# A change to a kernel

A Trainium2 kernel in Tile for eight cores. Each change is traced through the code before it is run; then its result is given, and at the end why.

## The inputs

From the reference program:

~~~python
D_MODEL = 1024
BATCH = 1
SEQ = 256
DEPTH = 1
D_MIX = D_MODEL
D_SSM = D_MIX // 2
D_ATTN = D_MIX - D_SSM
SSM_GROUP = 16
N_SSM_GROUPS = D_SSM // SSM_GROUP
SSM_STATE = 64
DT_MIN = 1e-3
DT_MAX = 1e-1
HEAD_DIM = 64
N_HEADS = D_ATTN // HEAD_DIM
MOBA_BLOCK = 256
MOBA_TOPK = 3
Q_CHUNK = 16
D_FF = -(-8 * D_MODEL // (3 * 256)) * 256
RMS_EPS = 1e-6
kernel_name = "hybrid_s5_moba_block"
_first_inputs = setup_float32
_narrow_inputs = setup_float32
~~~

The reference program's inputs, by name, type and shape, before any split over the cores:

~~~text
x: bfloat16 [1, 256, 1024]
g_pre_mix: bfloat16 [1, 1024]
w_in: bfloat16 [1, 1024, 2048]
ssm_a_re: bfloat16 [1, 32, 64]
ssm_a_im: bfloat16 [1, 32, 64]
ssm_log_dt: bfloat16 [1, 32]
ssm_b_re: bfloat16 [1, 32, 64, 16]
ssm_b_im: bfloat16 [1, 32, 64, 16]
ssm_c_re: bfloat16 [1, 32, 16, 64]
ssm_c_im: bfloat16 [1, 32, 16, 64]
ssm_d: bfloat16 [1, 32, 16]
w_glu: bfloat16 [1, 512, 512]
b_glu: bfloat16 [1, 512]
g_ssm_out: bfloat16 [1, 512]
g_attn_out: bfloat16 [1, 512]
w_out: bfloat16 [1, 1024, 1024]
g_post_mix: bfloat16 [1, 1024]
g_pre_ffn: bfloat16 [1, 1024]
w_gate: bfloat16 [1, 1024, 2816]
w_up: bfloat16 [1, 1024, 2816]
w_down: bfloat16 [1, 2816, 1024]
g_post_ffn: bfloat16 [1, 1024]
~~~

## The kernel

This version passes the check below. Lines that stand in the diff are not repeated here, as marked.

~~~python
# ... lines 1 to 4 stand in the diff
OP = mybir.AluOpType
AX = mybir.AxisListType
BF = mybir.dt.bfloat16
F32 = mybir.dt.float32
def input_shard_spec():
    a = ("core_a", "core_b", "hbm")
    spec = {n: (None, a, None) for n in ("ssm_a_re", "ssm_a_im", "ssm_d")}
    spec["ssm_log_dt"] = (None, a)
    for n in ("ssm_b_re", "ssm_b_im", "ssm_c_re", "ssm_c_im"):
        spec[n] = (None, a, None, None)
    spec["w_gate"] = (None, None, a)
    spec["w_up"] = (None, None, a)
    spec["w_down"] = (None, a, None)
    return spec
def kernel(tc, ins, outs):
    nc = tc.nc
    out = outs[0]
    V, S, P, T = nc.vector, nc.scalar, nc.gpsimd, nc.tensor
    EPS = 1e-6
    G8 = [list(range(8))]
    with (
        tc.sbuf_pool(name="sb", bufs=1) as sb,
        tc.psum_pool(name="ps", bufs=8) as pp,
    ):
        def psum(name, dt=F32):
            n = 512 if dt == F32 else 1024
            return pp.tile([128, n], dt, name=name, tag="bank")
        def tile(shape, dt, name):
            return sb.tile(shape, dt, name=name)
        YS = tile([128, 4, 32], BF, "YS")
        YA = tile([128, 4, 32], BF, "YA")
# ... lines 36 to 41 stand in the diff
        ar4 = tile([4, 2, 128], BF, "ar4")
        ar = tile([128, 2, 4], F32, "ar")
        ldt = tile([128, 4], BF, "ldt")
        BA = tile([128, 4, 16], BF, "BA")
        BB = tile([128, 4, 16], BF, "BB")
        gpre = tile([128, 8], BF, "gpre")
        cc = tile([64, 2, 128], BF, "cc")
        dsk = tile([64, 1], BF, "dsk")
        wgl = tile([128, 4, 512], BF, "wgl")
        wo = tile([128, 8, 1024], BF, "wo")
        bgl = tile([128, 512], BF, "bgl")
        gsa = tile([128, 2, 4], BF, "gsa")
        xo = tile([128, 256], BF, "xo")
        gpm = tile([128, 256], BF, "gpm")
        gffn = tile([128, 4, 2], BF, "gffn")
        wg = tile([128, 4, 704], BF, "wg")
# ... lines 58 to 110 stand in the diff
        V.memset(epst[:], EPS)
        onesf = tile([128, 128], F32, "onesf")
        V.memset(onesf[:], 1.0)
        onesb = tile([128, 32], BF, "onesb")
        V.memset(onesb[:], 1.0)
        iz = tile([64, 192], BF, "iz")
        V.memset(iz[:], 0.0)
        HX = tile([128, 7, 4, 16], BF, "HX")
        V.memset(HX[:, 4:7], 0.0)
        VZ1 = tile([128, 4, 4, 64], BF, "VZ1")
        V.memset(VZ1[:], 0.0)
        mgn = tile([128, 5, 4], F32, "mgn")
        V.memset(mgn[:, 4, :], 1.0)
# ... lines 124 to 129 stand in the diff
        rbp = psum("rbp")
        qp = psum("qp")
        vp = psum("vp")
        def heat(dst, n):
            for _ in range(n):
                T.matmul(dst[:, 0:512], lhsT=wj[:, 0:128], rhs=wj[:], start=True, stop=True, skip_group_check=True)
        ss = tile([128, 2], F32, "ss")
# ... lines 137 to 224 stand in the diff
        D = tile([128, 2, 16], F32, "D")
        Lf = L[:].rearrange("p a n g -> p a (n g)")
        V.tensor_tensor(D[:], Lf[:, :, 0:16], Lf[:, :, 4:20], OP.subtract)
        FA = tile([128, 2, 4, 4], F32, "FA")
        FB = tile([128, 2, 4, 4], F32, "FB")
        Dv = D[:].rearrange("p a (n g) -> p (a n) g", g=4)
        V.tensor_tensor(FA[:].rearrange("p a n g -> p (a n) g"), Dv, pa[:, 0].unsqueeze(1).broadcast_to([128, 8, 4]), OP.mult)
        V.tensor_tensor(FB[:].rearrange("p a n g -> p (a n) g"), Dv, pa[:, 1].unsqueeze(1).broadcast_to([128, 8, 4]), OP.mult)
        fr = tile([128, 4, 4], F32, "fr")
        fi = tile([128, 4, 4], F32, "fi")
        V.tensor_tensor(fr[:], FA[:, 0], FB[:, 1], OP.add)
        V.tensor_tensor(fi[:], FA[:, 1], FB[:, 0], OP.subtract)
        def co(c):
# ... lines 238 to 261 stand in the diff
                for l in range(2):
                    tau = 2 * h + l
                    for k in ks:
                        T.matmul(up[64 * l : 64 * l + 64, h * 64 : h * 64 + 64], lhsT=win[:, 4 * k, :],
                                 rhs=xT[:, k, tau * 64 : tau * 64 + 64], start=(k == 0 and h == 0), stop=(k == 7), skip_group_check=True)
            if q == 1:
                for h in range(2):
                    T.matmul(rbp[:, h * 128 : h * 128 + 128], lhsT=onesf[:], rhs=dg[:, h, :], start=True, stop=True)
            for k in ks:
                T.matmul(qp[:, 0:256], lhsT=win[:, 4 * k + 1 : 4 * k + 3, :].rearrange("p f c -> p (f c)"),
                         rhs=xT[:, k, :], start=(k == 0), stop=(k == 7), skip_group_check=True)
            for h in range(2):
# ... lines 274 to 280 stand in the diff
        W = tile([128, 2, 128], BF, "W")
        rb = tile([128, 4, 64], F32, "rb")
        S.copy(rb[:].rearrange("p t c -> p (t c)"), rbp[:, 0:256])
        S.copy(W[:].rearrange("p h m -> p (h m)"), wps[:, 0:256])
        Us = tile([128, 2, 64], BF, "Us")
        for l in range(2):
            sl = slice(64 * l, 64 * l + 64)
            V.tensor_tensor(Us[sl], up[sl, 0:128].rearrange("p (h c) -> p h c", h=2),
# ... lines 289 to 311 stand in the diff
            T.matmul(ep[:, 0:256], lhsT=W[:, h, :], rhs=UEf[h], start=(h == 0), stop=(h == 1), skip_group_check=True)
# ... lines 313 to 318 stand in the diff
                i0 = (3 - tau) + 2 * h
                own = tau // 2 == h
                if i0 + 2 <= 7:
                    T.matmul(o, lhsT=HXf[:, i0 * 64 : i0 * 64 + 128], rhs=CN, start=True, stop=not own, skip_group_check=True)
                if own:
                    l = tau % 2
                    T.matmul(o, lhsT=iz[:, 64 * (1 - l) : 64 * (1 - l) + 128], rhs=dD[:], start=False, stop=True, skip_group_check=True)
        m1 = tile([128, 256], F32, "m1")
        m2 = tile([128, 256], F32, "m2")
        mm = tile([128, 256], F32, "mm")
# ... lines 329 to 360 stand in the diff
            for h in range(2):
                T.matmul(yp[0:64, o : o + 64], lhsT=TT[:, h, tau, :], rhs=Us[:, h, :],
                         start=(tau == 0 and h == 0), stop=False, skip_group_check=True)
        for w_ in (wc, wn):
            for tau in range(4):
                o = tau * 64
# ... lines 367 to 389 stand in the diff
        for q in range(2):
            V.tensor_scalar_mul(pn[:, q, :], pe[:, q, :], rs[:, q : q + 1])
        ptp = psum("ptp", BF)
        for kt in range(2):
            for q in range(2):
                T.transpose(ptp[:, kt * 256 + q * 128 : kt * 256 + q * 128 + 128],
                            pn[:, q, kt * 128 : kt * 128 + 128], ident[:])
        pt = tile([128, 2, 256], BF, "pt")
        V.tensor_copy(pt[:].rearrange("p k q -> p (k q)"), ptp[:, 0:512])
# ... lines 399 to 415 stand in the diff
            mv = msum[:].rearrange("p (j i) -> p j i", j=4)
            P.affine_select(mv, mv, pattern=[[0, 4], [-1, 32]], compare_op=OP.not_equal, fill=1.0,
                            base=-32 * jj, channel_multiplier=1)
        perm = tile([128, 128], F32, "perm")
# ... lines 420 to 438 stand in the diff
            attg = tile([128, 4, 32], BF, "attg")
            V.tensor_tensor(attg[:], att, gsa[:, 1, :].unsqueeze(2).broadcast_to([128, 4, 32]), OP.mult)
            sqa = tile([128, 8, 32], BF, "sqa")
            V.scalar_tensor_tensor(sqa[:, 4:8], att, 4.0, att, OP.mult, OP.mult)
            glp = psum("glp")
            for e in range(4):
                o = glp[:, e * 32 : e * 32 + 32]
                T.matmul(o, lhsT=bgl[:].rearrange("p (m e) -> p e m", e=4)[:, e], rhs=onesb[:], start=True, stop=False)
                for g in range(4):
                    T.matmul(o, lhsT=wgl[:, g, :].rearrange("p (m e) -> p e m", e=4)[:, e], rhs=gel[:, g, :], start=False, stop=(g == 3))
            th_ = tile([128, 4, 32], F32, "th_")
            S.activation(th_[:].rearrange("p e i -> p (e i)"), glp[:, 0:128], AF.Tanh, scale=0.5)
            zg = tile([128, 4, 32], BF, "zg")
            V.scalar_tensor_tensor(zg[:], th_[:], 1.0, gelg[:], OP.add, OP.mult)
            z0 = tile([128, 4, 32], F32, "z0")
            V.scalar_tensor_tensor(z0[:], th_[:], 1.0, gel, OP.add, OP.mult)
            V.tensor_tensor(sqa[:, 0:4], z0[:], z0[:], OP.mult)
            ssp = psum("ssp")
            for y in (1, 0):
                for g in range(4):
                    for j in range(4):
                        T.matmul(ssp[32 * j : 32 * j + 32, y : y + 1], lhsT=sqa[:, 4 * y + g, :],
                                 rhs=onesb[:, 0:1], start=(g == 0), stop=(g == 3),
                                 skip_group_check=True, tile_position=(0, 32 * j))
            rst0 = tile([128, 2], F32, "rst0")
            S.activation(rst0[:], ssp[:, 0:2], AF.Sqrt, scale=1.0 / 2048, bias=epst[:])
            rst = tile([128, 2], F32, "rst")
            V.reciprocal(rst[:], rst0[:])
            oap = psum("oap")
            osp = psum("osp")
            for dst, src, y in ((oap, attg, 1), (osp, zg, 0)):
                for g in range(4):
                    for j in range(4):
                        T.matmul(dst[32 * j : 32 * j + 32, 0:256], lhsT=src[:, g, :],
                                 rhs=wo[:, 4 * y + g, j * 256 : j * 256 + 256], start=(g == 0), stop=(g == 3),
                                 skip_group_check=True, tile_position=(0, 32 * j))
            ya = tile([128, 256], F32, "ya")
            S.mul(ya[:], oap[:, 0:256], rst[:, 1:2])
            y = tile([128, 256], F32, "y")
            V.scalar_tensor_tensor(y[:], osp[:, 0:256], rst[:, 0:1], ya[:], OP.mult, OP.add)
            def rms_rows(srcs, nm, sel):
                col = tile([128, len(srcs)], F32, nm + "c")
                for i, s_ in enumerate(srcs):
                    jk = tile([128, 256], BF, nm + f"j{i}")
                    S.activation(jk[:, 0 : s_.shape[-1]], s_, AF.Square, accum_out=col[:, i : i + 1])
                rp = psum(nm + "p")
                for i in range(len(srcs)):
                    T.matmul(rp[:, 0:1], lhsT=sel[:], rhs=col[:, i : i + 1], start=(i == 0), stop=(i == len(srcs) - 1))
                m_ = tile([128, 1], F32, nm + "m")
                S.activation(m_[:], rp[:, 0:1], AF.Sqrt, scale=1.0 / 1024, bias=epst[:])
                r_ = tile([128, 1], F32, nm + "r")
                V.reciprocal(r_[:], m_[:])
                return r_
            ry = rms_rows([y[:]], "ry", msum)
            yg = tile([128, 256], F32, "yg")
            V.tensor_tensor(yg[:], y[:], gpm[:], OP.mult)
            x2 = tile([128, 256], F32, "x2")
            V.scalar_tensor_tensor(x2[:], yg[:], ry[:], xo[:], OP.mult, OP.add)
            xpp = psum("xpp")
            T.matmul(xpp[:, 0:256], lhsT=perm[:], rhs=x2[:], start=True, stop=True)
            x2p = tile([128, 256], F32, "x2p")
            V.tensor_copy(x2p[:], xpp[:, 0:256])
            rx = rms_rows([x2[:]], "rx", msum)
            h2 = tile([128, 128, 2], BF, "h2")
            V.tensor_scalar_mul(h2[:].rearrange("p c t -> p (c t)"), x2[:], rx[:])
            H = [tile([128, 128], BF, f"H{t}") for t in range(2)]
            for t in range(2):
                hp = psum(f"hp{t}", BF)
                T.transpose(hp[:, 0:128], h2[:, :, t], ident[:])
                V.tensor_tensor(
                    H[t][:].rearrange("p (j i) -> p j i", j=4), hp[:, 0:128].rearrange("p (j i) -> p j i", j=4),
                    gffn[:, :, t].unsqueeze(2).broadcast_to([128, 4, 32]), OP.mult)
                send(1 + t, HA[t][:], H[t][:], repeat="R p f -> S p R f")
            fw = [(0, 128, 2), (1, 128, 2), (256, 96, 1)]
            gup = [psum(f"gup{f}") for f in range(3)]
            for t in range(2):
                for f, (f0, fn, fst) in enumerate(fw):
                    for u, wt in enumerate((wg, wup)):
                        for j in range(4):
                            T.matmul(gup[f][0:fn, u * 256 : u * 256 + 256],
                                     lhsT=wt[:, j, t * 352 + f0 : t * 352 + f0 + (fn - 1) * fst + 1 : fst],
                                     rhs=HA[t][:, :, 32 * j : 32 * j + 32],
                                     start=(t == 0 and j == 0 and u == 0), stop=(t == 1 and j == 3),
                                     skip_group_check=True)
            fT = [tile([128, 256], BF, f"fT{f}") for f in range(3)]
            for f, (f0, fn, fst) in enumerate(fw):
                sg = tile([128, 256], F32, f"sg{f}")
                S.activation(sg[0:fn], gup[f][0:fn, 0:256], AF.Silu)
                V.tensor_tensor(fT[f][0:fn], sg[0:fn], gup[f][0:fn, 256:512], OP.mult)
            fo = psum("fo")
            for t in range(2):
                pt_ = tile([128, 8, 32, 4], BF, f"pw{t}")
                for j in range(4):
                    dp = psum(f"dp{t}{j}")
                    m = 2 * j + t
                    for f, (f0, fn, fst) in enumerate(fw):
                        T.matmul(dp[:, 0:256], lhsT=wd[0:fn, f, m * 128 : m * 128 + 128],
                                 rhs=fT[f][0:fn], start=(f == 0), stop=(f == 2))
                    dv = dp[:, 0:256].rearrange("p (s i) -> p s i", s=8)
                    if j % 2:
                        S.copy(pt_[:, :, :, j], dv)
                    else:
                        V.tensor_copy(pt_[:, :, :, j], dv)
                send(3 + t, PR[t][:], pt_[:].rearrange("p s i j -> p s (i j)"), rearrange="R p S f -> S p R f")
            for t in range(2):
                for r in range(8):
                    T.matmul(fo[:, t * 128 : t * 128 + 128], lhsT=PR[t][:, r, :], rhs=ident[:],
                             start=(r == 0), stop=(r == 7))
            rf = rms_rows([fo[:, 0:128], fo[:, 128:256]], "rf", msum2)
            fg = tile([128, 256], F32, "fg")
            V.tensor_tensor(fg[:], fo[:, 0:256], gpf[:], OP.mult)
            o_ = tile([128, 256], BF, "o_")
            V.scalar_tensor_tensor(o_[:], fg[:], rf[:], x2p[:], OP.mult, OP.add)
            send(5, OG[:], o_[:], repeat="R p f -> S p R f")
            nc.sync.dma_start(out=out[0].rearrange("(r i) (j c) -> (i j) r c", r=8, j=4), in_=OG[:])
~~~

## The check

Each version is built for the chip and then run in the instruction-level simulator with its race detector on. The run must end, and the outputs must be finite and agree with the reference within bounds. A version can fail by a data race, a semaphore race, a deadlock, NaN or inf, wrong values, a read of memory that it has not written, or a refusal by the build. The simulator fills memory that was never written with NaN and refuses most reads of bytes that still belong to an earlier tile. Tile gives a tile its slot at its first write; tiles of one tag take their slots in the order in which the code first writes them, while other ready work may be reordered; a deadlock over slots is found when the kernel is built.

## Change 1, to the kernel above

~~~diff
--- before.py
+++ after.py
@@ -1,4 +1,5 @@
 import math
+from contextlib import ExitStack
 import concourse.bass as bass
 from concourse import mybir
 AF = mybir.ActivationFunctionType
@@ -36,6 +37,17 @@
         HA = [tile([128, 8, 128], BF, f"HA{t}") for t in range(2)]
         PR = [tile([128, 8, 128], BF, f"PR{t}") for t in range(2)]
         OG = tile([128, 8, 256], BF, "OG")
+        stack = ExitStack()
+        ccx = stack.enter_context(tc.collective(
+            replica_groups=G8, sems=7,
+            shared_outs=[YS[:], YA[:], HA[0][:], HA[1][:], PR[0][:], PR[1][:], OG[:]]))
+        sems = ccx.sems
+        def send(i, dst, src, **kw):
+            inc = ccx.remote_dma_broadcast_einops(dst, src, remote_sem=sems[i], **kw)
+            ccx.wait_inc(sems[i], inc, acquire=[dst])
+        E = mybir.EngineType
+        order = ExitStack()
+        order.enter_context(tc.manual_schedule(engines={E.PE, E.DVE, E.Activation, E.SP, E.Pool}))
         x = ins["x"][0]
         xs = tile([128, 2, 1024], BF, "xs")
         win = tile([128, 32, 64], BF, "win")
@@ -58,53 +70,70 @@
         wup = tile([128, 4, 704], BF, "wup")
         wd = tile([128, 3, 1024], BF, "wd")
         gpf = tile([128, 256], BF, "gpf")
+        scl = tile([128, 4], F32, "scl")
+        V.memset(scl[:, 1:2], math.pi / 2)
+        V.memset(scl[0:64, 0:1], 6.2831850)
+        V.memset(scl[64:128, 0:1], -6.2831850)
+        V.memset(scl[0:64, 2:3], 1.0)
+        V.memset(scl[64:128, 2:3], -1.0)
+        nsg, hpi = scl[:, 2:3], scl[:, 1:2]
+        warm = tile([128, 1], F32, "warm")
+        S.activation(warm[:], hpi, AF.Sin)
         xv = x.rearrange("(c h l) d -> h l c d", h=2, l=2)
         nc.sync.dma_start(out=xs[:, 0, :], in_=xv[0])
+        S.dma_start(out=xs[:, 1, :], in_=xv[1])
         S.dma_start(out=ldt[:], in_=ins["ssm_log_dt"][0].partition_broadcast(128))
-        S.dma_start(out=xs[:, 1, :], in_=xv[1])
         for q, n in enumerate(("ssm_a_re", "ssm_a_im")):
             S.dma_start(out=ar4[:, q, :].rearrange("g (r p) -> g r p", r=2),
                         in_=ins[n][0].unsqueeze(1).broadcast_to([4, 2, 64]))
-        S.dma_start(out=cc[:, 0, 0:64], in_=ins["ssm_c_re"][0].rearrange("g h p -> (g h) p"))
-        S.dma_start(out=cc[:, 0, 64:128], in_=ins["ssm_c_im"][0].rearrange("g h p -> (g h) p"))
         pid = nc.sync.partition_id()
         wi = ins["w_in"][0].rearrange("(p k) (f c) -> p (k f) c", k=8, f=4)
-        for q in range(2):
+        def wload(q):
             nc.sync.dma_start(out=win[:, 16 * q : 16 * q + 16, :],
                               in_=wi[:, 16 * q : 16 * q + 16, bass.ds(pid * 64, 64)])
-        nc.sync.dma_start(out=dsk[:], in_=ins["ssm_d"][0].rearrange("g (h o) -> (g h) o", o=1))
+        wload(0)
+        nc.sync.dma_start(out=cc[:, 0, 0:64], in_=ins["ssm_c_re"][0].rearrange("g h p -> (g h) p"))
+        nc.sync.dma_start(out=cc[:, 0, 64:128], in_=ins["ssm_c_im"][0].rearrange("g h p -> (g h) p"))
+        wload(1)
         nc.sync.dma_start(out=wgl[:], in_=ins["w_glu"][0].rearrange("(p g) e -> p g e", g=4))
+        wov = ins["w_out"][0].rearrange("(y p g) e -> y p g e", y=2, g=4)
+        nc.sync.dma_start(out=wo[:, 0:4, :], in_=wov[0])
         nc.sync.dma_start(out=gsa[:, 0, :], in_=ins["g_ssm_out"][0].rearrange("(p g) -> p g", g=4))
         nc.sync.dma_start(out=gsa[:, 1, :], in_=ins["g_attn_out"][0].rearrange("(p g) -> p g", g=4))
-        wov = ins["w_out"][0].rearrange("(y p g) e -> y p g e", y=2, g=4)
-        for y in (1, 0):
-            nc.sync.dma_start(out=wo[:, 4 * y : 4 * y + 4, :], in_=wov[y])
         V.memset(bgl[:], 0.0)
         nc.sync.dma_start(out=bgl[0:1, :], in_=ins["b_glu"][:, :])
+        nc.sync.dma_start(out=wo[:, 4:8, :], in_=wov[1])
+        nc.sync.dma_start(out=xo[:], in_=x[bass.ds(pid * 32, 32), :].rearrange("i (j c) -> j i c", j=4))
+        nc.sync.dma_start(out=gpm[:], in_=ins["g_post_mix"][0].rearrange("(j c) -> j c", j=4).unsqueeze(1).broadcast_to([4, 32, 256]))
+        nc.sync.dma_start(out=gffn[:], in_=ins["g_pre_ffn"][0].rearrange("(j c t) -> c j t", j=4, t=2))
+        nc.sync.dma_start(out=gpf[:], in_=ins["g_post_ffn"][0].rearrange("(j c) -> j c", j=4).unsqueeze(0).broadcast_to([32, 4, 256]))
         ident = tile([128, 128], BF, "ident")
         P.memset(ident[:], 0.0)
         P.affine_select(ident[:], ident[:], pattern=[[-1, 128]], compare_op=OP.not_equal,
                         fill=1.0, base=0, channel_multiplier=1)
         P.dma_start(out=gpre[:], in_=ins["g_pre_mix"][0].rearrange("(p k) -> p k", k=8))
-        P.dma_start(out=BA[0:64], in_=ins["ssm_b_re"][0].rearrange("g p h -> p g h"))
-        P.dma_start(out=BA[64:128], in_=ins["ssm_b_im"][0].rearrange("g p h -> p g h"))
+        P.dma_start(out=dsk[:], in_=ins["ssm_d"][0].rearrange("g (h o) -> (g h) o", o=1))
         kk = tile([128, 64], F32, "kk")
         P.iota(kk[:], pattern=[[4, 64]], base=0, channel_multiplier=0, allow_small_or_imprecise_dtypes=True)
         nn = tile([128, 5], F32, "nn")
         P.iota(nn[:], pattern=[[-1, 5]], base=4, channel_multiplier=0, allow_small_or_imprecise_dtypes=True)
+        kix = tile([128, 256], F32, "kix")
+        P.iota(kix[:], pattern=[[1, 4], [4, 64]], base=0, channel_multiplier=0, allow_small_or_imprecise_dtypes=True)
+        qix = tile([128, 2], F32, "qix")
+        for l in range(2):
+            P.iota(qix[64 * l : 64 * l + 64], pattern=[[2, 2]], base=l, channel_multiplier=4, allow_small_or_imprecise_dtypes=True)
+        mg = tile([128, 4], F32, "mg")
+        P.memset(mg[:], 1.0)
+        for l in range(2):
+            sl = slice(64 * l, 64 * l + 64)
+            P.affine_select(mg[sl], mg[sl], pattern=[[-16, 4]], compare_op=OP.is_ge, fill=0.0,
+                            base=0, channel_multiplier=1)
+            P.affine_select(mg[sl], mg[sl], pattern=[[16, 4]], compare_op=OP.is_ge, fill=0.0,
+                            base=15, channel_multiplier=-1)
+        wj = tile([128, 512], BF, "wj")
+        V.memset(wj[:], 0.0)
         ebase = tile([128, 4], F32, "ebase")
         V.memset(ebase[:], math.e)
-        wj = tile([128, 512], BF, "wj")
-        V.memset(wj[:], 0.0)
-        scl = tile([128, 4], F32, "scl")
-        V.memset(scl[0:64, 0:1], 6.2831850)
-        V.memset(scl[64:128, 0:1], -6.2831850)
-        V.memset(scl[:, 1:2], math.pi / 2)
-        V.memset(scl[0:64, 2:3], 1.0)
-        V.memset(scl[64:128, 2:3], -1.0)
-        nsg, hpi = scl[:, 2:3], scl[:, 1:2]
-        warm = tile([128, 1], F32, "warm")
-        S.activation(warm[:], scl[:, 1:2], AF.Sin)
         mhalf = tile([128, 2], F32, "mhalf")
         V.memset(mhalf[:], -0.5)
         epst = tile([128, 1], F32, "epst")
@@ -124,6 +153,11 @@
         identf = tile([128, 128], F32, "identf")
         V.tensor_copy(identf[:], ident[:])
         V.tensor_copy(iz[:, 64:128], ident[0:64, 0:64])
+        V.tensor_scalar_mul(kk[:], kk[:], 1.0 / (2 * math.pi))
+        V.tensor_scalar_mul(nn[:], nn[:], 1.0 / (2 * math.pi))
+        cmask = tile([128, 2, 256], BF, "cmask")
+        for q in range(2):
+            V.tensor_scalar(cmask[:, q, :], kix[:], qix[:, q : q + 1], -1.0e30, OP.is_gt, OP.mult)
         up = psum("up")
         xp = [psum(f"xp{q}", BF) for q in range(2)]
         cps = psum("cps", BF)
@@ -137,88 +171,87 @@
         junk = tile([128, 1024], BF, "junk")
         junk2 = tile([128, 1024], BF, "junk2")
         xT = tile([128, 8, 256], BF, "xT")
-        heat(up, 8)
-        for h in range(2):
-            S.activation((junk, junk2)[h][:], xs[:, h, :], AF.Square, accum_out=ss[:, h : h + 1])
+        def xtr(h):
             for k in range(8):
-                T.transpose(xp[k // 4][:, (k % 4) * 256 + h * 128 : (k % 4) * 256 + h * 128 + 128],
+                T.transpose(xp[h][:, k * 128 : k * 128 + 128],
                             xs[:, h, :].rearrange("s (c k) -> s k c", k=8)[:, k], ident[:])
+        heat(up, 6)
+        xtr(0)
+        for q in range(2):
+            T.transpose(cps[:, 128 + 4 * q : 132 + 4 * q], ar4[:, q, :], ident[0:4, 0:4])
+        xtr(1)
+        S.activation(junk[:], xs[:, 0, :], AF.Square, accum_out=ss[:, 0:1])
+        S.dma_start(out=BA[0:64], in_=ins["ssm_b_re"][0].rearrange("g p h -> p g h"))
+        S.dma_start(out=BA[64:128], in_=ins["ssm_b_im"][0].rearrange("g p h -> p g h"))
+        S.activation(junk2[:], xs[:, 1, :], AF.Square, accum_out=ss[:, 1:2])
         dt = tile([128, 4], F32, "dt")
         P.tensor_tensor(dt[:], ebase[:], ldt[:], OP.pow)
+        def xev(h):
+            V.tensor_tensor(
+                xT[:, 0:4, h * 128 : h * 128 + 128],
+                xp[h][:, 0:512].rearrange("p (k s) -> p k s", k=4),
+                gpre[:, 0:4].unsqueeze(2).broadcast_to([128, 4, 128]), OP.mult)
+        gprf = tile([128, 4], F32, "gprf")
+        V.tensor_copy(gprf[:], gpre[:, 4:8])
+        dD = tile([64, 64], BF, "dD")
+        V.tensor_scalar_mul(dD[:], ident[0:64, 0:64], dsk[:])
+        V.tensor_copy(ar[:].rearrange("p q g -> p (q g)"), cps[:, 128:136])
+        xev(0)
         sq = tile([128, 2, 4], F32, "sq")
         den = tile([128, 4], F32, "den")
         pa = tile([128, 2, 4], F32, "pa")
-        V.tensor_scalar_mul(nn[:], nn[:], 1.0 / (2 * math.pi))
-        V.tensor_scalar_mul(kk[:], kk[:], 1.0 / (2 * math.pi))
-        for q in range(2):
-            T.transpose(cps[:, 128 + 4 * q : 132 + 4 * q], ar4[:, q, :], ident[0:4, 0:4])
-        V.tensor_copy(ar[:].rearrange("p q g -> p (q g)"), cps[:, 128:136])
-        V.tensor_tensor(sq[:], ar[:], ar[:], OP.mult)
-        V.tensor_tensor(den[:], sq[:, 0], sq[:, 1], OP.add)
-        V.reciprocal(den[:], den[:])
-        V.tensor_tensor(pa[:], ar[:], den[:].unsqueeze(1).broadcast_to([128, 2, 4]), OP.mult)
-        gprf = tile([128, 4], F32, "gprf")
-        V.tensor_copy(gprf[:], gpre[:, 4:8])
-        def xev(h):
-            V.tensor_tensor(
-                xT[:, 0:4, h * 128 : h * 128 + 128],
-                xp[0][:].rearrange("p (k s) -> p k s", k=4)[:, :, h * 128 : h * 128 + 128],
-                gpre[:, 0:4].unsqueeze(2).broadcast_to([128, 4, 128]), OP.mult)
-        xev(0)
         tr = tile([128, 2, 4], F32, "tr")
-        V.tensor_tensor(tr[:], ar[:], dt[:].unsqueeze(1).broadcast_to([128, 2, 4]), OP.mult)
-        P.tensor_tensor(mgn[:, 3, :], ebase[:], tr[:, 0], OP.pow)
         a5 = tile([128, 20], F32, "a5")
         r5 = tile([128, 20], F32, "r5")
         f5 = tile([128, 20], F32, "f5")
         b5 = tile([128, 20], F32, "b5")
         MAGIC = 12582912.0
+        V.tensor_tensor(tr[:], ar[:], dt[:].unsqueeze(1).broadcast_to([128, 2, 4]), OP.mult)
+        P.tensor_tensor(mgn[:, 3, :], ebase[:], tr[:, 0], OP.pow)
+        V.tensor_tensor(sq[:], ar[:], ar[:], OP.mult)
         V.tensor_tensor(a5[:].rearrange("p (n g) -> p n g", g=4), tr[:, 1].unsqueeze(1).broadcast_to([128, 5, 4]),
                         nn[:].unsqueeze(2).broadcast_to([128, 5, 4]), OP.mult)
+        V.tensor_tensor(den[:], sq[:, 0], sq[:, 1], OP.add)
         V.tensor_scalar(r5[:], a5[:], MAGIC, MAGIC, OP.add, OP.subtract)
+        V.reciprocal(den[:], den[:])
         V.tensor_tensor(f5[:], a5[:], r5[:], OP.subtract)
+        V.tensor_tensor(pa[:], ar[:], den[:].unsqueeze(1).broadcast_to([128, 2, 4]), OP.mult)
         V.scalar_tensor_tensor(b5[:], f5[:], -1.0, f5[:], OP.mult, OP.max)
-        sc5 = tile([128, 2, 20], F32, "sc5")
-        S.activation(sc5[:, 1, :], f5[:], AF.Sin, scale=6.2831850)
-        S.activation(sc5[:, 0, :], b5[:], AF.Sin, scale=-6.2831850, bias=hpi)
-        xev(1)
-        for k in range(4, 8):
-            S.mul(xT[:, k, :], xp[1][:, (k - 4) * 256 : (k - 4) * 256 + 256], gprf[:, k - 4 : k - 3])
         ms = tile([128, 2], F32, "ms")
         V.tensor_scalar(ms[:], ss[:], 1.0 / 1024, EPS, OP.mult, OP.add)
         r1 = tile([128, 2], F32, "r1")
         P.tensor_tensor(r1[:], ms[:], mhalf[:], OP.pow)
+        sc5 = tile([128, 2, 20], F32, "sc5")
+        def xeva(h, k):
+            S.mul(xT[:, k, h * 128 : h * 128 + 128], xp[h][:, k * 128 : k * 128 + 128], gprf[:, k - 4 : k - 3])
+        xeva(0, 4)
+        xeva(0, 5)
+        S.activation(sc5[:, 1, :], f5[:], AF.Sin, scale=6.2831850)
+        S.activation(sc5[:, 0, :], b5[:], AF.Sin, scale=-6.2831850, bias=hpi)
+        xeva(0, 6)
+        xeva(0, 7)
+        xev(1)
+        for k in range(4, 8):
+            xeva(1, k)
+        V.tensor_copy(cc[:, 1, 0:64], cc[:, 0, 64:128])
+        V.tensor_copy(cc[:, 1, 64:128], cc[:, 0, 0:64])
+        V.tensor_scalar_mul(BB[0:64], BA[64:128], -1.0)
+        V.tensor_copy(BB[64:128], BA[0:64])
+        for q in range(2):
+            T.transpose(cps[:, q * 64 : q * 64 + 64], cc[:, q, :], ident[0:64, 0:64])
         aK = tile([128, 256], F32, "aK")
         rK = tile([128, 256], F32, "rK")
         P.tensor_tensor(
             aK[:].rearrange("p (g k) -> p g k", g=4),
             tr[:, 1].unsqueeze(2).broadcast_to([128, 4, 64]),
             kk[:].unsqueeze(1).broadcast_to([128, 4, 64]), OP.mult)
-        mg = tile([128, 4], F32, "mg")
-        P.memset(mg[:], 1.0)
-        for l in range(2):
-            sl = slice(64 * l, 64 * l + 64)
-            P.affine_select(mg[sl], mg[sl], pattern=[[-16, 4]], compare_op=OP.is_ge, fill=0.0,
-                            base=0, channel_multiplier=1)
-            P.affine_select(mg[sl], mg[sl], pattern=[[16, 4]], compare_op=OP.is_ge, fill=0.0,
-                            base=15, channel_multiplier=-1)
-        kix = tile([128, 256], F32, "kix")
-        P.iota(kix[:], pattern=[[1, 4], [4, 64]], base=0, channel_multiplier=0, allow_small_or_imprecise_dtypes=True)
-        qix = tile([128, 2], F32, "qix")
-        for l in range(2):
-            P.iota(qix[64 * l : 64 * l + 64], pattern=[[2, 2]], base=l, channel_multiplier=4, allow_small_or_imprecise_dtypes=True)
-        V.tensor_copy(cc[:, 1, 0:64], cc[:, 0, 64:128])
-        V.tensor_copy(cc[:, 1, 64:128], cc[:, 0, 0:64])
-        for q in range(2):
-            T.transpose(cps[:, q * 64 : q * 64 + 64], cc[:, q, :], ident[0:64, 0:64])
-        CA = tile([128, 4, 16], BF, "CA")
-        CB = tile([128, 4, 16], BF, "CB")
-        V.tensor_scalar_mul(CA[:].rearrange("p g h -> p (g h)"), cps[:, 0:64], nsg)
-        V.tensor_scalar_mul(CB[:].rearrange("p g h -> p (g h)"), cps[:, 64:128], -1.0)
-        V.tensor_scalar_mul(BB[0:64], BA[64:128], -1.0)
-        V.tensor_copy(BB[64:128], BA[0:64])
+        P.tensor_scalar(rK[:], aK[:], MAGIC, MAGIC, OP.add, OP.subtract)
+        P.tensor_tensor(aK[:], aK[:], rK[:], OP.subtract)
+        D0 = tile([128, 4, 64], F32, "D0")
         V.tensor_tensor(mgn[:, 2, :], mgn[:, 3, :], mgn[:, 3, :], OP.mult)
         V.tensor_tensor(mgn[:, 0:2, :], mgn[:, 2:4, :], mgn[:, 2, :].unsqueeze(1).broadcast_to([128, 2, 4]), OP.mult)
+        P.tensor_copy(D0[:], mgn[:, 0, :].unsqueeze(2).broadcast_to([128, 4, 64]))
+        P.memset(D0[:, :, 0:1], 0.0)
         L = tile([128, 2, 5, 4], F32, "L")
         V.tensor_tensor(L[:].rearrange("p a n g -> p a (n g)"), sc5[:],
                         mgn[:].rearrange("p n g -> p (n g)").unsqueeze(1).broadcast_to([128, 2, 20]), OP.mult)
@@ -238,24 +271,30 @@
             return c.unsqueeze(3).broadcast_to([128, 4, 4, 16])
         def bt(m):
             return m[:].unsqueeze(1).broadcast_to([128, 4, 4, 16])
+        dg = tile([128, 2, 128], F32, "dg")
+        for h in range(2):
+            S.mul(dg[:, h, :], identf[:], r1[:, h : h + 1])
+        CA = tile([128, 4, 16], BF, "CA")
+        CB = tile([128, 4, 16], BF, "CB")
+        S.mul(CA[:].rearrange("p g h -> p (g h)"), cps[:, 0:64], nsg)
+        S.mul(CB[:].rearrange("p g h -> p (g h)"), cps[:, 64:128], -1.0)
         u1 = tile([128, 4, 4, 16], F32, "u1")
         u2 = tile([128, 4, 4, 16], F32, "u2")
         V.tensor_tensor(u1[:], bt(BA), co(fr[:]), OP.mult)
         V.tensor_tensor(u2[:], bt(BB), co(fi[:]), OP.mult)
         V.tensor_tensor(HX[:, 0:4], u1[:], u2[:], OP.add)
-        dg = tile([128, 2, 128], F32, "dg")
-        for h in range(2):
-            V.tensor_scalar_mul(dg[:, h, :], identf[:], r1[:, h : h + 1])
-        D0 = tile([128, 4, 64], F32, "D0")
+        sq8 = tile([128, 2], F32, "sq8")
+        V.tensor_scalar_mul(sq8[:], r1[:], 0.125)
+        nsq8 = tile([128, 2], F32, "nsq8")
+        V.tensor_scalar_mul(nsq8[:], r1[:], -0.125)
         v1 = tile([128, 4, 4, 16], F32, "v1")
         v2 = tile([128, 4, 4, 16], F32, "v2")
         P.tensor_tensor(v1[:], bt(CA), co(L[:, 0, 0:4]), OP.mult)
         P.tensor_tensor(v2[:], bt(CB), co(L[:, 1, 0:4]), OP.mult)
         for g in range(4):
             P.tensor_tensor(VZ1[:, g, :, 16 * g : 16 * g + 16], v1[:, :, g, :], v2[:, :, g, :], OP.add)
-        P.tensor_copy(D0[:], mgn[:, 0, :].unsqueeze(2).broadcast_to([128, 4, 64]))
-        P.memset(D0[:, :, 0:1], 0.0)
-        heat(qp, 4)
+        heat(qp, 3)
+        wps = psum("wps", BF)
         for q in range(2):
             ks = range(4 * q, 4 * q + 4)
             for h in range(2):
@@ -274,7 +313,6 @@
                 for k in ks:
                     T.matmul(vp[:, h * 64 : h * 64 + 64], lhsT=xT[:, k, h * 128 : h * 128 + 128],
                              rhs=win[:, 4 * k + 3, :], start=(k == 0 and h == 0), stop=(k == 7), skip_group_check=True)
-        wps = psum("wps", BF)
         for h in range(2):
             T.transpose(wps[:, h * 128 : h * 128 + 128],
                         HX[:, 2 * h : 2 * h + 2].rearrange("p t g h -> p (t g h)"), ident[:])
@@ -289,23 +327,18 @@
                             rb[:].rearrange("p (h l) c -> p l h c", l=2)[sl, l], OP.mult)
         UE = tile([128, 2, 4, 64], BF, "UE")
         for g in range(4):
-            if g < 3:
-                V.tensor_scalar_mul(UE[:, :, g, :], Us[:], mg[:, g : g + 1])
-            else:
-                S.mul(UE[:, :, g, :], Us[:], mg[:, g : g + 1])
-        V.tensor_scalar(rK[:], aK[:], MAGIC, MAGIC, OP.add, OP.subtract)
-        V.tensor_tensor(aK[:], aK[:], rK[:], OP.subtract)
-        V.scalar_tensor_tensor(rK[:], aK[:], -1.0, aK[:], OP.mult, OP.max)
+            V.tensor_scalar_mul(UE[:, :, g, :], Us[:], mg[:, g : g + 1])
+        qT = tile([64, 256], BF, "qT")
+        kT = tile([64, 256], BF, "kT")
+        vs = tile([128, 2, 64], BF, "vs")
+        S.copy(qT[:], qp[0:64, 0:256])
         COSt = tile([128, 256], BF, "COSt")
         SINt = tile([128, 256], BF, "SINt")
+        S.activation(SINt[:], aK[:], AF.Sin, scale=scl[:, 0:1])
+        S.activation(rK[:], aK[:], AF.Abs)
         S.activation(COSt[:], rK[:], AF.Sin, scale=-6.2831850, bias=hpi)
-        S.activation(SINt[:], aK[:], AF.Sin, scale=scl[:, 0:1])
         COS, SIN = COSt[:], SINt[:]
-        dD = tile([64, 64], BF, "dD")
-        V.tensor_scalar_mul(dD[:], ident[0:64, 0:64], dsk[:])
-        tps = psum("tps")
-        HXf = HX[:].rearrange("p t g h -> p (t g h)")
-        CN = CA[:].rearrange("p g h -> p (g h)")
+        V.tensor_tensor(kT[:], qp[64:128, 0:256], rb[:].rearrange("p t c -> p (t c)")[64:128], OP.mult)
         ep = psum("ep")
         UEf = [UE[:, h].rearrange("p g c -> p (g c)") for h in range(2)]
         for h in range(2):
@@ -313,6 +346,14 @@
         for h in range(2):
             T.matmul(ep[0:64, 256:512], lhsT=W[:, h, 64:128], rhs=UEf[h], start=(h == 0), stop=(h == 1), skip_group_check=True)
             T.matmul(ep[64:128, 256:512], lhsT=W[:, h, 0:64], rhs=UEf[h], start=(h == 0), stop=(h == 1), skip_group_check=True)
+        sp = psum("sp")
+        for q in range(2):
+            o = sp[:, q * 256 : q * 256 + 256]
+            T.matmul(o, lhsT=ident[:], rhs=cmask[:, q, :], start=True, stop=False, skip_group_check=True)
+            T.matmul(o, lhsT=qT[:, q * 128 : q * 128 + 128], rhs=kT[:], start=False, stop=True, skip_group_check=True)
+        tps = psum("tps")
+        HXf = HX[:].rearrange("p t g h -> p (t g h)")
+        CN = CA[:].rearrange("p g h -> p (g h)")
         for h in range(2):
             for tau in range(4):
                 o = tps[:, (h * 4 + tau) * 64 : (h * 4 + tau) * 64 + 64]
@@ -329,32 +370,29 @@
         V.tensor_tensor(m1[:], ep[:, 0:256], COS, OP.mult)
         V.tensor_tensor(m2[:], ep[:, 256:512], SIN, OP.mult)
         V.tensor_tensor(mm[:], m1[:], m2[:], OP.add)
+        mx = tile([128, 2], F32, "mx")
+        V.tensor_reduce(mx[:], sp[:].rearrange("p (q k) -> p q k", q=2), AX.X, OP.max)
+        nb = tile([128, 2], F32, "nb")
         ws = tile([128, 256], BF, "ws")
+        V.tensor_tensor(nb[:], mx[:], nsq8[:], OP.mult)
         V.tensor_tensor_scan(ws[:], D0[:].rearrange("p g k -> p (g k)"), mm[:], 0.0, OP.mult, OP.add)
-        qT = tile([64, 256], BF, "qT")
-        kT = tile([64, 256], BF, "kT")
-        vs = tile([128, 2, 64], BF, "vs")
-        S.copy(qT[:], qp[0:64, 0:256])
         TT = tile([128, 2, 4, 64], BF, "TT")
         for g in range(4):
             S.mul(TT[:].rearrange("p a t (g h) -> p (a t) g h", g=4)[:, :, g, :],
                   tps[:].rearrange("p (a g h) -> p a g h", g=4, h=16)[:, :, g, :], mg[:, g : g + 1])
+        pe = tile([128, 2, 256], BF, "pe")
+        sm = tile([128, 2], F32, "sm")
+        for q in range(2):
+            S.activation(pe[:, q, :], sp[:, q * 256 : q * 256 + 256], AF.Exp, bias=nb[:, q : q + 1],
+                         scale=sq8[:, q : q + 1], accum_out=sm[:, q : q + 1])
         for h in range(2):
             S.mul(vs[:, h, :], vp[:, h * 64 : h * 64 + 64], r1[:, h : h + 1])
         wc = tile([128, 4, 64], BF, "wc")
         wn = tile([128, 4, 64], BF, "wn")
+        wnf = wn[:].rearrange("p g k -> p (g k)")
         V.tensor_tensor(wc[:].rearrange("p g k -> p (g k)"), ws[:], COS, OP.mult)
-        wnf = wn[:].rearrange("p g k -> p (g k)")
         V.tensor_tensor(wnf[0:64], ws[64:128], SIN[64:128], OP.mult)
         V.tensor_tensor(wnf[64:128], ws[0:64], SIN[0:64], OP.mult)
-        V.tensor_tensor(kT[:], qp[64:128, 0:256], rb[:].rearrange("p t c -> p (t c)")[64:128], OP.mult)
-        cmask = tile([128, 2, 256], BF, "cmask")
-        for q in range(2):
-            V.tensor_scalar(cmask[:, q, :], kix[:], qix[:, q : q + 1], -1.0e30, OP.is_gt, OP.mult)
-        sq8 = tile([128, 2], F32, "sq8")
-        V.tensor_scalar_mul(sq8[:], r1[:], 0.125)
-        nsq8 = tile([128, 2], F32, "nsq8")
-        V.tensor_scalar_mul(nsq8[:], r1[:], -0.125)
         yp = psum("yp")
         for tau in range(4):
             o = tau * 64
@@ -367,23 +405,6 @@
                 for g in range(4):
                     T.matmul(yp[0:64, o + 1 : o + 64], lhsT=VZ1[:, g, 3 - tau, :], rhs=w_[:, g, 0:63],
                              start=False, stop=(w_ is wn and g == 3 and tau == 3), skip_group_check=True)
-        Zs = tile([64, 8, 32], BF, "Zs")
-        Za = tile([64, 8, 32], BF, "Za")
-        S.activation(Zs[:].rearrange("p s (c t) -> p t (s c)", t=4), yp[0:64, 0:256].rearrange("p (t c) -> p t c", t=4), AF.Gelu_apprx_tanh)
-        sp = psum("sp")
-        for q in range(2):
-            o = sp[:, q * 256 : q * 256 + 256]
-            T.matmul(o, lhsT=ident[:], rhs=cmask[:, q, :], start=True, stop=False, skip_group_check=True)
-            T.matmul(o, lhsT=qT[:, q * 128 : q * 128 + 128], rhs=kT[:], start=False, stop=True, skip_group_check=True)
-        mx = tile([128, 2], F32, "mx")
-        V.tensor_reduce(mx[:], sp[:].rearrange("p (q k) -> p q k", q=2), AX.X, OP.max)
-        nb = tile([128, 2], F32, "nb")
-        V.tensor_tensor(nb[:], mx[:], nsq8[:], OP.mult)
-        pe = tile([128, 2, 256], BF, "pe")
-        sm = tile([128, 2], F32, "sm")
-        for q in range(2):
-            S.activation(pe[:, q, :], sp[:, q * 256 : q * 256 + 256], AF.Exp, bias=nb[:, q : q + 1],
-                         scale=sq8[:, q : q + 1], accum_out=sm[:, q : q + 1])
         rs = tile([128, 2], F32, "rs")
         V.reciprocal(rs[:], sm[:])
         pn = tile([128, 2, 256], BF, "pn")
@@ -399,17 +420,10 @@
         op = psum("op")
         for kt in range(2):
             T.matmul(op[0:64, 0:256], lhsT=vs[:, kt, :], rhs=pt[:, kt, :], start=(kt == 0), stop=(kt == 1))
-        S.copy(Za[:].rearrange("p s (c t) -> p t (s c)", t=4), op[0:64, 0:256].rearrange("p (t c) -> p t c", t=4))
-        P.tensor_copy(wg[0:1, 0, 0:1], Zs[0:1, 0, 0:1])
-        nc.sync.dma_start(out=xo[:], in_=x[bass.ds(pid * 32, 32), :].rearrange("i (j c) -> j i c", j=4))
-        nc.sync.dma_start(out=gpm[:], in_=ins["g_post_mix"][0].rearrange("(j c) -> j c", j=4).unsqueeze(1).broadcast_to([4, 32, 256]))
-        nc.sync.dma_start(out=gffn[:], in_=ins["g_pre_ffn"][0].rearrange("(j c t) -> c j t", j=4, t=2))
-        nc.sync.dma_start(out=gpf[:], in_=ins["g_post_ffn"][0].rearrange("(j c) -> j c", j=4).unsqueeze(0).broadcast_to([32, 4, 256]))
-        nc.sync.dma_start(out=wg[:], in_=ins["w_gate"][0].rearrange("(j c t) f -> c j (t f)", j=4, t=2))
-        nc.sync.dma_start(out=wup[:], in_=ins["w_up"][0].rearrange("(j c t) f -> c j (t f)", j=4, t=2))
-        wdv = ins["w_down"][0]
-        nc.sync.dma_start(out=wd[:, 0:2, :], in_=wdv[0:256, :].rearrange("(p f) d -> p f d", f=2))
-        nc.sync.dma_start(out=wd[0:96, 2, :], in_=wdv[256:352, :])
+        Zs = tile([64, 8, 32], BF, "Zs")
+        Za = tile([64, 8, 32], BF, "Za")
+        S.activation(Zs[:].rearrange("p s (c t) -> p t (s c)", t=4), yp[0:64, 0:256].rearrange("p (t c) -> p t c", t=4), AF.Gelu_apprx_tanh)
+        V.tensor_copy(Za[:].rearrange("p s (c t) -> p t (s c)", t=4), op[0:64, 0:256].rearrange("p (t c) -> p t c", t=4))
         msum = tile([128, 128], F32, "msum")
         P.memset(msum[:], 0.0)
         for jj in range(4):
@@ -420,19 +434,21 @@
         P.memset(perm[:], 0.0)
         mv = perm[:].rearrange("p (i j) -> p i j", j=4)
         P.affine_select(mv, mv, pattern=[[-1, 32], [-32, 4]], compare_op=OP.not_equal, fill=1.0, base=0, channel_multiplier=1)
-        msum2 = tile([128, 128], F32, "msum2")
-        P.memset(msum2[:], 1.0)
-        mv = msum2[:].rearrange("p (i j) -> p i j", j=4)
-        P.affine_select(mv, mv, pattern=[[-4, 32], [0, 4]], compare_op=OP.is_ge, fill=0.0, base=0, channel_multiplier=1)
-        P.affine_select(mv, mv, pattern=[[4, 32], [0, 4]], compare_op=OP.is_ge, fill=0.0, base=3, channel_multiplier=-1)
-        with tc.collective(replica_groups=G8, sems=7,
-                           shared_outs=[YS[:], YA[:], HA[0][:], HA[1][:], PR[0][:], PR[1][:], OG[:]]) as ccx:
-            sems = ccx.sems
-            def send(i, dst, src, **kw):
-                inc = ccx.remote_dma_broadcast_einops(dst, src, remote_sem=sems[i], **kw)
-                ccx.wait_inc(sems[i], inc, acquire=[dst])
+        order.close()
+        with stack:
             send(0, YS[:], Zs[:], rearrange="R (h g) S f -> S (R h) g f", sizes=dict(g=4, h=16))
             send(6, YA[:], Za[:], rearrange="R (h g) S f -> S (R h) g f", sizes=dict(g=4, h=16))
+            P.tensor_copy(wg[0:1, 0, 0:1], Za[0:1, 0, 0:1])
+            nc.sync.dma_start(out=wg[:], in_=ins["w_gate"][0].rearrange("(j c t) f -> c j (t f)", j=4, t=2))
+            nc.sync.dma_start(out=wup[:], in_=ins["w_up"][0].rearrange("(j c t) f -> c j (t f)", j=4, t=2))
+            wdv = ins["w_down"][0]
+            nc.sync.dma_start(out=wd[:, 0:2, :], in_=wdv[0:256, :].rearrange("(p f) d -> p f d", f=2))
+            nc.sync.dma_start(out=wd[0:96, 2, :], in_=wdv[256:352, :])
+            msum2 = tile([128, 128], F32, "msum2")
+            P.memset(msum2[:], 1.0)
+            mv = msum2[:].rearrange("p (i j) -> p i j", j=4)
+            P.affine_select(mv, mv, pattern=[[-4, 32], [0, 4]], compare_op=OP.is_ge, fill=0.0, base=0, channel_multiplier=1)
+            P.affine_select(mv, mv, pattern=[[4, 32], [0, 4]], compare_op=OP.is_ge, fill=0.0, base=3, channel_multiplier=-1)
             gel, att = YS[:], YA[:]
             gelg = tile([128, 4, 32], BF, "gelg")
             V.scalar_tensor_tensor(gelg[:], gel, 0.5, gsa[:, 0, :].unsqueeze(2).broadcast_to([128, 4, 32]), OP.mult, OP.mult)
~~~

### Trace

1. Hunks in order.
- Import: `ExitStack` added.
- Head: `tc.collective(... sems=7 ...)` opens early, followed by `tc.manual_schedule` over PE, DVE, Activation, SP and Pool. `send` is now defined here.
- Loads: `scl` and `warm` move first; `cc` goes to SP, `dsk` to Pool, `BA` to Activation; `xo`, `gpm`, `gffn`, `gpf` are earlier; `kix`, `qix`, `mg` are earlier.
- Prep: scaling of `kk` and `nn` and the build of `cmask` are earlier.
- Transposes: `xp[h]` is now split by token half instead of by k half; `xev` and `xeva` follow.
- Angles: `rK`, `aK`, `D0` go to Pool; `dg`, `CA`, `CB` to ScalarE; `AF.Abs` replaces a DVE max.
- Attention: `qT`, `kT`, `sp`, `mx`, `pe` are earlier; tag "bank" order changes.
- Tail: `Zs`, `Za`, FFN weight loads and `msum2` move; `order.close()`, then `with stack:`.

2. `xp` layout. `xtr(h)` writes `xp[h][:, k * 128 : k * 128 + 128]`, an F=1024 BF tile. k=0 gives 0:128, k=3 gives 384:512, k=7 gives 896:1024, which is 2048 bytes, one bank. `xev(h)` reads `xp[h][:, 0:512]` as k=0..3, s=128 into `xT[:, 0:4, h*128...]`. `xeva(h, k)` reads k=4..7, for example 512:640 into `xT[:, 4, ...]`, with `gprf[:, 0:1]`. For h=1, k=7 it reads 896:1024 with `gprf[:, 3:4]`. All of `xT` is covered once per half. The layout agrees.

3. Does this split make a bank conflict? Formerly VectorE read xp[0] and ScalarE read xp[1]. Now `xev(1)` on VectorE and `xeva(1, k)` on ScalarE read one bank on all quadrants. The Trainium skill's PSUM page says colliding reads count too. These reads carry no data dependency on each other. Tile's bank tracker serializes any same-bank pair of two engines within a tensor, reads included, and manual ordering sets the order on a queue rather than dropping dependencies. Trace order is `xev(0)`, `xeva(0,4..7)`, `xev(1)`, `xeva(1,4..7)`, so each added wait points backwards. ScalarE at `xeva(0,4)` waits for `xev(0)`, and `xev(0)` waits only on PE, `gpre` and earlier DVE work. No loop arises. The final phase has the same shape: `fo` is read by `rms_rows` on ScalarE and by `fg` on VectorE without a data link. Closed by that tracker.

4. `cps`. PE writes columns 128:136 from `ar4`; VectorE copies them into `ar`; PE later writes 0:64 and 64:128 from `cc`; ScalarE reads these for `CA` and `CB`. The `ar` copy precedes the `cc` transposes in the trace, so the bank has ordered users. `cc[:, 1]` is written by two DVE copies after the SP loads. `nsg` is `scl[:, 2:3]`, written by two memsets at the top. ScalarE may read PSUM and take a [128,1] scale. Closed.

5. Slots of "bank", eight of them. First writes: `up` (heat), `xp0`, `cps`, `xp1`, `qp` (heat), `vp`, `rbp` (in q=1), `wps`. That is exactly eight. Moving the `wps` call above the loop changes no first write. Next come `ep`, `sp`, `tps`, `yp`, `ptp`, `op`, six tiles. Before `ep`, the last accesses of `up` (`Us`), `xp0`, `cps` (`CB`), `xp1`, `rbp` (`rb`) and `wps` (`W`) are all earlier in the trace. That frees six. In strict rotation `ptp` takes the fifth slot, `qp`, whose readers `qT` and `kT` are earlier; `op` takes `vp`, whose reader `vs` is earlier. No first write waits on a later instruction.

6. Can fixed queue order stall five engines? A cycle needs some instruction waiting on one later in the trace. Queues were followed:
- ScalarE: Square of `xs[:, 0]`, `BA` loads, Square of `xs[:, 1]`, `xeva(0,4)` waiting for `gprf`, and the two Sins waiting for `f5` and `b5`.
- DVE: `gprf`, `dD`, `ar`, `xev(0)`, `tr` waiting for Pool's `dt`, then `ms` waiting for both Squares, which sit ahead of `xeva`.
- Pool: `dt` waits for `ldt`, `mgn[:, 3]` for `tr`, `r1` for `ms`, then `aK` and `rK`, then `D0` for `mgn[:, 0:2]`, then `v1` for `CA` and `L`.
- PE: `rbp` waits for `dg`; `ep` for `W` and `UE`; `sp` for `qT`, `kT`, `cmask`; `tps` for `CA`, `dD`; `yp` for `TT`, `wc`, `wn`, `VZ1`; `ptp` for `pn`.
- DVE's `pn` needs `sm` from `pe`, which ScalarE issues before `Zs`, the op that needs `yp`.
Every wait points back in the trace.

7. Names moved earlier. `cmask` reads `kix` and `qix`, both iota outputs above it. `kk` and `nn` are scaled after their iotas and before `aK` and `a5`. `ebase` and `mhalf` precede the pows. `wj` is cleared before `heat(up, 6)`. `dD` reads `dsk`, loaded by the Pool queue. `dg` reads `identf` and `r1`. `nb` reads `nsq8`, written before the projection loop. `rb` is written before `kT`. `L` reads `sc5` after both Sins. No read lacks a writer.

8. Angle arithmetic. Pool runs `P.tensor_scalar(rK[:], aK[:], MAGIC, MAGIC, OP.add, OP.subtract)`, the form DVE used, then overwrites `aK` by the remainder. The operands are SBUF F32. Each Q7 core touches only its own partitions, so the Pool staleness warning does not apply. ScalarE then does SIN of `aK`, `AF.Abs` into `rK`, COS of `rK`. Abs equals the old max of -f and f, and the skill's ScalarE page says abs is in every table set. The write to `rK` follows Pool's read of it through `aK`. Whether Pool rounds between the two operators the Trainium skill does not say; its elementwise path is fp32, so the rounding trick has the same basis.

9. `sp` accumulation. For q=0, start=True clears the bank and writes the mask, then q·k adds. For q=1, start=True clears bits again, after group 0 is complete; 0:256 keeps its data. `mx` reads 512 columns after both. `pe` reads `sp` after `nb`, a data link. `kT` reads `qp` and `rb` at partitions 64:128, with only one PSUM input. Closed.

10. Collective opened early. The shared tiles `YS`, `YA`, `HA`, `PR`, `OG` have no local write or read before the sends, each has its own tag and bufs=1, so an early peer write meets no other occupant. Sends remain on seven separate indices: 0, 6, 1, 2, 3, 4, 5, each with its `wait_inc` and `acquire=[dst]`. `order.close()` leaves the inner context before `with stack:` closes the outer one, so nesting is right. Sends come after the ordered region. How entry emits ready signals is not shown; nothing printed makes them wait on local compute.

11. Tail. `P.tensor_copy(wg[0:1, 0, 0:1], Za[0:1, 0, 0:1])` follows `Za`'s write; the `wg` load overwrites that element afterwards, as a tracked WAW. `wup` and `wd` load before the FFN reads them. `msum2` is finished before `rf`. `Za` on VectorE reads `op` and writes BF to SBUF, a legal move. No SBUF tile is added, so no space sum is needed.

12. Weighing. No certain fault stands. The riskiest new access is the shared read of `xp[h]` by VectorE and ScalarE, closed by Tile's same-bank serialization; behind it comes the fixed queue order, closed by all waits pointing back. A residue remains in the unseen behaviour of an early collective around a manual schedule. The forecast is a pass.

Verdict before the run: it passes the check (chance of passing: 82 in 100).

### Result

The version passed the check.

## Why change 1 passed

A near version read memory that it had not written, or went out of bounds:

~~~text
concourse.bass_interp.WorkerFailure: Worker process crashed during simulation: 3 (exit code 1), 4 (exit code 1), 5 (exit code 1), 6 (exit code 1), 7 (exit code 1), 8 (exit code 1)
Worker 3 raised RuntimeError: Attempt to read data for sbuf tensor mgn_203 (id: 51) accessed memory that's uninitialized
(The other workers' errors are in this exception's `raised`, and on stderr.)
~~~

From that version to this one:

~~~diff
--- before.py
+++ after.py
@@ -249,8 +249,8 @@
         P.tensor_tensor(aK[:], aK[:], rK[:], OP.subtract)
         D0 = tile([128, 4, 64], F32, "D0")
+        V.tensor_tensor(mgn[:, 2, :], mgn[:, 3, :], mgn[:, 3, :], OP.mult)
+        V.tensor_tensor(mgn[:, 0:2, :], mgn[:, 2:4, :], mgn[:, 2, :].unsqueeze(1).broadcast_to([128, 2, 4]), OP.mult)
         P.tensor_copy(D0[:], mgn[:, 0, :].unsqueeze(2).broadcast_to([128, 4, 64]))
         P.memset(D0[:, :, 0:1], 0.0)
-        V.tensor_tensor(mgn[:, 2, :], mgn[:, 3, :], mgn[:, 3, :], OP.mult)
-        V.tensor_tensor(mgn[:, 0:2, :], mgn[:, 2:4, :], mgn[:, 2, :].unsqueeze(1).broadcast_to([128, 2, 4]), OP.mult)
         L = tile([128, 2, 5, 4], F32, "L")
         V.tensor_tensor(L[:].rearrange("p a n g -> p a (n g)"), sc5[:],
~~~

One place that a small reorder breaks is the decay table. `P.tensor_copy(D0[:], mgn[:, 0, :]...)` moved up to just after Pool's reduction of `aK`, so it needs the two DVE products that fill `mgn` ahead of it in the code. Only row 4 (`V.memset(mgn[:, 4, :], 1.0)`) and row 3 (Pool's pow) exist before them. `V.tensor_tensor(mgn[:, 2, :], mgn[:, 3, :], mgn[:, 3, :], OP.mult)` makes row 2, and `V.tensor_tensor(mgn[:, 0:2, :], ...)` makes rows 0 and 1. In this version both lines stand before the copy, so the copy gets a wait on DVE.

The rule is that Tile draws dependencies from the order in which the code issues accesses: a read issued before a write cannot wait for it, and the later write waits for the read instead. The near version issues the copy first. Its run stopped on `mgn_203` being read uninitialized. The message names the tensor, not the instruction; the reader is the `D0` copy, since these reordered lines are the only difference and the near version has no writer of row 0 above the copy. In the kernel before the change, the copy stood much later, after `VZ1` was filled, and so after both products.

The trace in hindsight. The forecast was right. Step 6 decided it: it walks Pool's queue and lists "then `D0` for `mgn[:, 0:2]`" among the waits that point back, and that is the ordering the near run lacks. It gave the pair only a clause; step 7 checks moved reads without naming `mgn`, and step 12 ranks the shared `xp[h]` bank as riskiest instead. Step 1 is wrong on one item: it says that `D0` goes to Pool, but `P.tensor_copy(D0[:], ...)` was on Pool before the change and only moved earlier, and the product that fills `aK` was on Pool before too; what went to Pool is the reduction of `aK` through `rK`. Step 8 left Pool's rounding between the two operators open and step 10 the entry of the collective, which is not printed; the simulator pass settles both for the check only, and no run on a chip is shown.

To carry over. When a copy of a table row is moved earlier or to another engine, check that every instruction that writes that row is issued above it in the code, because a read issued first gets no wait on its writer.
